# A change to a kernel

A Trainium2 kernel in Tile. Each change is traced through the code before it is run; then its result is given, and at the end why.

## The inputs

From the reference program:

~~~python
D_MODEL = 1024
BATCH = 1
SEQ = 256
DEPTH = 4
DEC_BATCH = 1
DEC_SEQ = 64
PAST_LEN = 256
CHUNK = 64
N_MIXERS = 3
N_RET = (DEPTH + 2) // 3
N_POOL = (DEPTH + 1) // 3
N_ATT = DEPTH // 3
D_FF = 2816
EPS = 1e-6
RET_HEADS = 4
RET_DK = D_MODEL // RET_HEADS
RET_DV = 2 * D_MODEL // RET_HEADS
ROPE_BASE = 10000.0
POOL_WINDOWS = (2, 4, 8, 16)
POOL_GROUPS = 4
POOL_GC = D_MODEL // POOL_GROUPS
POOL_BUF = 15
ATT_HEADS = 16
ATT_HD = D_MODEL // ATT_HEADS
LEFT_CHUNKS = 8
BAND_ROWS = LEFT_CHUNKS * CHUNK
REL_MIN = -(CHUNK - 1)
REL_MAX = 256
REL_SIZE = REL_MAX - REL_MIN + 1
NEG_INF = -1e30
kernel_name = 'hybrid_streaming_encoder_step'
F32 = jnp.float32
_drawn_inputs = setup_inputs
def setup_inputs(seed: int = 0) -> dict:
    key = jax.random.key(seed)
    ks = jax.random.split(key, 26)
    def nrm(k, shape, scale):
        return jax.random.normal(k, shape, F32) * scale
    wc = min(BAND_ROWS, PAST_LEN)
    d = D_MODEL
    return {
        'x_prompt': nrm(ks[0], (BATCH, SEQ, d), 1.0),
        'x_sample': nrm(ks[1], (DEC_BATCH, DEC_SEQ, d), 1.0),
        'c_prompt': nrm(ks[2], (BATCH, d), 1.0),
        'c_sample': nrm(ks[3], (DEC_BATCH, d), 1.0),
        'state_ret': nrm(ks[4], (N_RET, DEC_BATCH, RET_HEADS, RET_DK, RET_DV), 0.5),
        'state_pool': nrm(ks[5], (N_POOL, DEC_BATCH, POOL_BUF, d), 1.0),
        'cache_att_k': nrm(ks[6], (N_ATT, DEC_BATCH, wc, ATT_HEADS, ATT_HD), 1.0),
        'cache_att_v': nrm(ks[7], (N_ATT, DEC_BATCH, wc, ATT_HEADS, ATT_HD), 1.0),
        'norm_g': 1.0 + nrm(ks[8], (DEPTH, 3, d), 0.02),
        'ada_w': nrm(ks[9], (DEPTH, d, 9 * d), 0.5 * d ** -0.5),
        'ada_b': nrm(ks[10], (DEPTH, 9 * d), 0.02),
        'ffn1_w_in': nrm(ks[11], (DEPTH, d, 2 * D_FF), d ** -0.5),
        'ffn1_w_out': nrm(ks[12], (DEPTH, D_FF, d), D_FF ** -0.5),
        'ffn2_w_in': nrm(ks[13], (DEPTH, d, 2 * D_FF), d ** -0.5),
        'ffn2_w_out': nrm(ks[14], (DEPTH, D_FF, d), D_FF ** -0.5),
        'ret_w_in': nrm(ks[15], (N_RET, d, 6 * d), d ** -0.5),
        'ret_w_out': nrm(ks[16], (N_RET, 2 * d, d), (2 * d) ** -0.5),
        'ret_gn_g': 1.0 + nrm(ks[17], (N_RET, RET_HEADS, RET_DV), 0.02),
        'pool_w': nrm(ks[18], (N_POOL, POOL_GROUPS, POOL_GC, POOL_GC), POOL_GC ** -0.5),
        'pool_b': nrm(ks[19], (N_POOL, d), 0.02),
        'pool_scale': 1.0 + nrm(ks[20], (N_POOL, d), 0.02),
        'att_w_qkv': nrm(ks[21], (N_ATT, d, 3 * d), d ** -0.5),
        'att_w_o': nrm(ks[22], (N_ATT, d, d), d ** -0.5),
        'att_q_g': 1.0 + nrm(ks[23], (N_ATT, ATT_HD), 0.02),
        'att_k_g': 1.0 + nrm(ks[24], (N_ATT, ATT_HD), 0.02),
        'att_rel_bias': nrm(ks[25], (N_ATT, ATT_HEADS, REL_SIZE), 0.5),
    }
def setup_inputs(seed=0):
    import zlib
    import numpy as np
    out = dict(_drawn_inputs(seed))
    spreads = {}
    factors = {'cache_att_k': 2.8, 'ret_gn_g': 8.0, 'pool_b': 4.746, 'pool_scale': 8.0, 'att_q_g': 8.0}
    for name, (base, spread) in spreads.items():
        noise = np.random.default_rng([zlib.crc32(name.encode()), seed]).standard_normal(out[name].shape)
        drawn = base * np.exp(spread * noise) if base else spread * noise
        out[name] = __import__('jax').numpy.asarray(drawn.astype(out[name].dtype))
    for name, factor in factors.items():
        out[name] = (out[name] * factor).astype(out[name].dtype)
    return out
~~~

## The kernel

This version passes the check below. Parts that the changes do not touch are left out, as marked.

~~~python
import heapq
from collections import deque
from contextlib import ExitStack
import numpy as np
import concourse.bass as bass
import concourse.tile as tile
from concourse import mybir
from concourse._compat import with_exitstack
F32 = mybir.dt.float32
F32R = mybir.dt.float32r
I32 = mybir.dt.int32
AF = mybir.ActivationFunctionType
ALU = mybir.AluOpType
AX = mybir.AxisListType
PSUM = bass.MemoryType.PSUM
P = 128
D = 1024
KT = D // P
NP_, NS = 256, 64
NT = NP_ + NS
SEQS = ((0, NP_), (NP_, NT))
TOKT = ((0, 128), (128, 256), (256, 320))
NB = NT + 2
# ... lines 24 to 26 left out
FT = DFF // P
EPS = 1e-6
RH, RDK, RDV = 4, 256, 512
WINDOWS = (2, 4, 8, 16)
NBUF = 15
NPAIR = 8
HD = 64
REL_MIN, REL_MAX = -63, 256
NEG = -1e30
GAMMA = [1.0 - 2.0 ** (-5.0 - h) for h in range(RH)]
# ... lines 37 to 46 stand in the diff
def sub_tiles(kind, layer):
    j = layer // 3
    out = []
    if kind in ("ffn1", "ffn2"):
        wi, wo = kind + "_w_in", kind + "_w_out"
        for m in range(FT):
            for kt in range(KT):
                out.append((wi, layer, kt, m * P))
                out.append((wi, layer, kt, DFF + m * P))
        for m in range(KT):
            for kt in range(FT):
                out.append((wo, layer, kt, m * P))
    elif kind == "ret":
        for h in range(RH):
            for base, n, w in ((0, 2, RDK), (D, 2, RDK), (2 * D, 4, RDV), (4 * D, 4, RDV)):
# ... lines 62 to 68 stand in the diff
                for m in range(2):
                    out.append(("pool_w", (j, g), kt, m * P))
    else:
        for hp, part in att_columns():
# ... lines 73 to 89 stand in the diff
        starts.append(n)
        n += len(sub_tiles(kind, layer)) // 8
    return starts, n
def ada_plan(subs):
    starts, total = chunk_starts(subs)
    due, room = {}, [0.0] * total
    for n, (kind, layer) in enumerate(subs):
        w_in = {"ffn1": 44, "ffn2": 44, "ret": 48, "att": 24, "pool": 0}[kind]
        due[3 * n + 2] = starts[n] + w_in
        if n + 1 < len(subs):
# ... lines 100 to 102 left out
        for c in range(size):
            if 3 <= c < size - 2:
                room[starts[n] + c] = (ROOM_IN if c < w_in else ROOM_OUT)[kind[:3]]
# ... lines 106 to 117 left out
    at = 1.0
    for i, v in enumerate(on_pe):
        rest = min((due[u] - 2 - at) / (KT / PE_STEP * (k + 1)) for k, u in enumerate(on_pe[i:]))
        for kt in range(0, KT, PE_STEP):
            plan.setdefault(int(at), []).append(("a", v, kt))
            at += max(0.0, rest)
    return plan
def ada_layout(subs):
    return {v: what for todo in ada_plan(subs).values() for what, v, _ in todo} | {0: "a", 1: "a"}
class Consts:
    def __init__(self):
        self.at, self.parts, self.n = {}, [], 0
    def add(self, name, a):
        a = np.asarray(a, np.float32).reshape(P, -1)
        self.at[name] = (self.n, self.n + a.shape[1])
        self.parts.append(a)
        self.n += a.shape[1]
def constants():
# ... lines 136 to 142 left out
    own = (np.arange(P) >= NP_ - NPOOL + P) & (np.arange(P) < NT - NPOOL + P)
# ... lines 144 to 146 left out
def tables():
    c = Consts()
    half = RDK // 2
    inv = np.float32(10000.0) ** (-np.arange(half, dtype=np.float32) / np.float32(half))
    ang = np.arange(NT, dtype=np.float32)[None, :] * inv.astype(np.float32)[:, None]
# ... lines 152 to 161 left out
    c.add("qdec", np.broadcast_to(g ** (np.arange(NS) + 1.0)[None, None, :], (P, RH, NS)))
    return c
def windows():
    out = np.zeros((P, 4, 448))
    for g, w in enumerate(WINDOWS):
# ... lines 167 to 171 left out
        for i in range(NS):
# ... lines 173 to 176 left out
            out[first + NT + 1, g, c] = min(i + 1, w) / w - 1.0
    return out.astype(np.float32)
CONSTS, TABLES = constants(), tables()
class Stream:
    def __init__(self, k, subs):
        self.k, self.nc = k, k.nc
        self.plan = ada_plan(subs)
        _, self.total = chunk_starts(subs)
        self.units = [("a", 1, kt) for kt in range(KT)]
        self.units += [("a", 0, kt) for kt in range(6)] + [("m", 0)] + [("a", 0, kt) for kt in range(6, 8)]
        self.units += [("m", c) for c in range(1, min(AHEAD, self.total))]
        for n in range(self.total):
            todo = self.plan.get(n, [])
            if n + AHEAD < self.total:
                self.units.append(("m", n + AHEAD))
            self.units += [("a", v, i + kt) for what, v, i in todo if what == "a" for kt in range(PE_STEP)]
# ... lines 193 to 196 left out
        self.chunk, self.pos = -1, 8
        for _ in range(NRAW):
            self.load()
    def load(self):
        if self.next_load >= len(self.units):
            return
        u = self.units[self.next_load]
        self.next_load += 1
        t = self.k.raw.tile([P, 1024], F32, tag="raw", name="raw")
        src = self.k.wmain[u[1]] if u[0] == "m" else self.k.wada[u[1], u[2]]
        self.nc.sync.dma_start(out=t, in_=src)
        self.loaded.append((u, t))
# ... lines 209 to 218 left out
    def split_lo(self, c):
        if c < self.total:
            hi, t = self.split_t[c]
            lo = self.k.split.tile([P, 1024], F32R, tag="lo", name="lo")
            self.nc.vector.tensor_tensor(out=lo, in0=t, in1=hi.bitcast(F32), op=ALU.subtract)
            self.load()
            self.split_t[c][1] = lo
    def next_tile(self):
        return self.next_tiles(1)
    def next_tiles(self, n):
        if self.pos == 8:
            self.split_t.pop(self.chunk, None)
            self.chunk += 1
            self.pos = 0
            self.split_hi(self.chunk + AHEAD)
            self.k.tick()
            for what, v, i in self.plan.get(self.chunk, []):
# ... lines 236 to 243 stand in the diff
        hi, lo = self.split_t[self.chunk]
        s = slice(self.pos * P, (self.pos + n) * P)
        self.pos += n
        return hi[:, s], lo[:, s]
class Kernel:
    def __init__(self, ctx, tc, a, subs):
        self.tc, self.nc, self.a = tc, tc.nc, a
        self.subs = subs
# ... lines 252 to 258 stand in the diff
        self.mod = ctx.enter_context(tc.tile_pool(name="mod", bufs=4))
        self.small = ctx.enter_context(tc.tile_pool(name="small", bufs=2))
        self.twin = ctx.enter_context(tc.tile_pool(name="twin", bufs=NTWIN))
        self.wide = ctx.enter_context(tc.tile_pool(name="wide", bufs=NWIDE))
        self.mm = ctx.enter_context(tc.tile_pool(name="mm", bufs=2, space=PSUM))
        self.wk = ctx.enter_context(tc.tile_pool(name="wk", bufs=3, space=PSUM))
        self.adap = ctx.enter_context(tc.tile_pool(name="adap", bufs=1, space=PSUM))
        def load(name, shape):
            t = one.tile(shape, F32, tag=name, name=name)
            self.nc.sync.dma_start(out=t, in_=a[name])
# ... lines 269 to 274 stand in the diff
        cst = load("cst", [P, CONSTS.n])
# ... lines 276 to 281 stand in the diff
                lo, hi = TABLES.at[name]
                ap = tab[:, lo:hi]
                return ap.rearrange("p (a b) -> p a b", b=dims[1]) if dims else ap
            self.cos, self.sin = const("cos"), const("sin")
# ... lines 286 to 292 stand in the diff
        self.rx = one.tile([P, NPOOL], F32, tag="rx", name="rx")
        self.acc = one.tile([P, 384], F32, tag="acc", name="acc")
        self.cpad = one.tile([P, KT, 32], F32, tag="cpad", name="cpad")
        nc.vector.memset(self.rx, 1.0)
        nc.vector.memset(self.acc, 0.0)
        nc.vector.memset(self.cpad, 0.0)
        self.modv = {}
        self.ada_ps = None
    def mm3(self, out, hi, lo, xh, xl, start, stop):
        t = self.nc.tensor
        t.matmul(out=out, lhsT=hi, rhs=xh, start=start, stop=False)
# ... lines 304 to 318 stand in the diff
        return self.wide.tile([P, NT], F32, tag="wide", name=name)
    def parts(self, src):
        t = self.twins("part", F32R)
        hi, lo = t[:, 0, 0:NT], t[:, 1, 0:NT]
        self.nc.scalar.activation(out=hi, in_=src, func=AF.Copy)
        self.nc.vector.tensor_tensor(out=lo, in0=src, in1=hi.bitcast(F32), op=ALU.subtract)
        return hi, lo
    def parts_later(self, src, done):
        t = self.twins("part", F32R)
        hi, lo = t[:, 0, 0:NT], t[:, 1, 0:NT]
# ... lines 329 to 332 left out
        self.at(1, rest)
# ... lines 334 to 346 left out
    def at(self, delay, f):
        self.queued += 1
        heapq.heappush(self.queue, (self.now + delay, self.queued, f))
    def after_norm(self, delay, f):
        self.at(max(delay, self.rx_at - self.now), f)
    def tick(self):
        self.now += 1
        while self.queue and self.queue[0][0] <= self.now:
# ... lines 355 to 358 left out
    def ada_pe(self, v, kts):
        nc = self.nc
        for kt in kts:
            if kt == 0:
                self.ada_ps = self.adap.tile([P, 256], F32, tag="ada", name="ada")
            t = self.stream.take(("a", v, kt))
# ... lines 365 to 367 left out
            self.stream.load()
        if kts[-1] == KT - 1:
            tr = self.small.tile([P, KT, 32], F32, tag="adat", name="adat", bufs=1)
# ... lines 371 to 373 left out
    def ada_dve(self, v, i):
# ... lines 375 to 377 left out
        t = self.stream.take(("d", v, i))
        for s in range(2):
            nc.vector.scalar_tensor_tensor(out=self.junk, in0=t, scalar=1.0, in1=self.cb[:, s], op0=ALU.mult,
                                           op1=ALU.mult, accum_out=self.modv[v][:, i, s:s + 1])
        self.stream.load()
        if i == KT - 1:
            self.ada_end(v, self.modv[v], self.modv[v])
    def ada_end(self, v, o, src):
# ... lines 386 to 389 left out
        kind = self.subs[n][0]
# ... lines 391 to 396 left out
    def operand_hi(self, n, t):
        g = self.modv[3 * n + 1]
        for s, (b, e) in enumerate(SEQS):
            self.nc.scalar.activation(out=self.xh[:, t, b:e], in_=self.x[:, t, b:e], func=AF.Copy,
                                      scale=g[:, t, s:s + 1])
    def operand_lo(self, n, t):
        g = self.modv[3 * n + 1]
        for s, (b, e) in enumerate(SEQS):
# ... lines 405 to 407 left out
    def square(self, t):
        sq = self.acc if t == 0 else self.single("sq")
        self.nc.scalar.activation(out=sq[:, 0:NT], in_=self.x[:, t, :], func=AF.Square)
        return sq
    def add_square(self, t, sq):
        if t:
            self.nc.vector.tensor_tensor(out=self.acc[:, 0:NT], in0=self.acc[:, 0:NT], in1=sq[:, 0:NT], op=ALU.add)
    def shift_columns(self, n):
        nc = self.nc
        b = self.modv[3 * n]
        nc.scalar.activation(out=self.xh[:, :, NT:NB], in_=b, func=AF.Copy)
        nc.vector.tensor_tensor(out=self.xl[:, :, NT:NB], in0=b, in1=self.xh[:, :, NT:NB].bitcast(F32), op=ALU.subtract)
    def rstd(self, cols):
        ps = self.wk.tile([P, 512], F32, tag="wk", name="stat")
        for k, (b, e) in enumerate(cols):
            self.nc.tensor.matmul(out=ps[:, k:k + 1], lhsT=self.acc[:, b:e], rhs=self.ones, start=True, stop=True)
        m = self.small.tile([P, 3], F32, tag="m3", name="m3")
        self.nc.vector.tensor_scalar(out=m, in0=ps[:, 0:3], scalar1=1.0 / D, scalar2=EPS, op0=ALU.mult, op1=ALU.add)
        return self.rsqrt(m, 3)
    def begin(self):
        nc = self.nc
        st = {}
        def stat():
            st["y"] = self.rstd(tuple((P * k, P * k + P) for k in range(3)))
        def spread():
            y = st["y"]
            ps = self.wk.tile([P, 512], F32, tag="wk", name="rps")
            for k, (b, e) in enumerate(TOKT):
# ... lines 436 to 444 stand in the diff
        g = self.modv[3 * n + 2] if gain is None else gain
        for s, (b, e) in enumerate(SEQS):
            nc.vector.scalar_tensor_tensor(out=self.x[:, m, b:e], in0=ps[:, b:e], scalar=g[:, m, s:s + 1],
                                           in1=self.x[:, m, b:e], op0=ALU.mult, op1=ALU.add)
        self.after_residual(n, m)
    def after_residual(self, n, m):
        if n + 1 == len(self.subs):
            self.nc.scalar.dma_start(out=self.a["yt"][:, m], in_=self.x[:, m])
            return
# ... lines 454 to 458 left out
        self.unfinished = rest
        if m == KT - 1:
            self.finish_operand()
        else:
            self.at(1, self.finish_operand)
    def finish_operand(self):
        f, self.unfinished = self.unfinished, None
        if f is not None:
            f()
    def project(self, ps, ncol=NB):
        for kt in range(KT):
            hi, lo = self.stream.next_tile()
# ... lines 471 to 476 left out
        return [t[:, i] for i in range(n)]
    def shifted(self, t, func=AF.Identity):
        for s, (b, e) in enumerate(SEQS):
            self.nc.scalar.activation(out=t[:, b:e], in_=t[:, b:e], func=func, bias=t[:, NT + s:NT + s + 1])
        return t
    def ffn(self, n):
        nc = self.nc
        hid = []
        def evac(ps):
# ... lines 486 to 492 stand in the diff
        self.begin()
        for m in range(FT):
            ps = self.banks()
            for kt in range(KT):
                for i in range(2):
                    hi, lo = self.stream.next_tile()
                    self.mm3(ps[:, i, 0:NB], hi, lo, self.xh[:, kt, 0:NB], self.xl[:, kt, 0:NB], kt == 0, kt == KT - 1)
            self.after_norm(1, lambda ps=ps: evac(ps))
        for m in range(KT):
            po = self.bank()
            for kt in range(FT):
                hi, lo = self.stream.next_tile()
                if m == 0 and kt == 0:
                    if n + 1 < len(self.subs):
                        self.shift_columns(n + 1)
                if kt >= len(hid):
                    self.flush()
                h, l = hid[kt]
                self.mm3(po[:, 0:NT], hi, lo, h, l, kt == 0, kt == FT - 1)
            self.residual(n, m, po)
    def retention(self, n, layer):
        nc, a, j = self.nc, self.a, layer // 3
        with self.tc.tile_pool(name=f"ret{n}", bufs=2) as rp:
            y1 = [None] * (4 * RH)
# ... lines 517 to 523 stand in the diff
        vt = rp.tile([P, 3, RDV], F32, tag="vt", name="vt", bufs=1)
        kd = rp.tile([P, 3, RDK], F32, tag="kd", name="kd", bufs=1)
        sd = rp.tile([P, 448], F32, tag="sd", name="sd", bufs=1)
        qd = rp.tile([P, 2, NS], F32, tag="qd", name="qd", bufs=1)
        mv = self.small.tile([P, 3, 2], F32, tag="mv", name="mv")
        def wk():
            return self.wk.tile([P, 512], F32, tag="wk", name="wk")
        def linear(ps, dst):
            dst += [self.shifted(t) for t in self.normed(ps)]
        def gated(ps):
            g.extend(self.shifted(t, AF.Silu) for t in self.normed(ps))
        def rotate(z):
            z0, z1 = (t[:, 0:NT] for t in z)
            r = self.twins("rot")
            r0, r1 = r[:, 0, 0:NT], r[:, 1, 0:NT]
# ... lines 539 to 548 left out
        def k_rows(ts):
            ps = wk()
            for i, t in enumerate(ts):
                b, e = TOKT[t]
                for d in range(2):
                    nc.tensor.transpose(out=ps[0:e - b, 256 * i + P * d:256 * i + P * d + P], in_=k[d][:, b:e],
                                        identity=self.ident)
            for i, t in enumerate(ts):
                for b, e, o in halves(t):
                    nc.scalar.activation(out=kd[o:o + e, t, :], in_=ps[b:e, 256 * i:256 * i + 256], func=AF.Copy,
                                         scale=self.kdec[b:e, h, t:t + 1])
        def v_rows(t):
            b, e = TOKT[t]
            ps = wk()
            for i in range(4):
                nc.tensor.transpose(out=ps[0:e - b, P * i:P * i + P], in_=v[i][:, b:e], identity=self.ident)
            for b, e, o in halves(t):
                nc.scalar.activation(out=vt[o:o + e, t, :], in_=ps[b:e, :], func=AF.Copy)
        def scores():
            ps = wk()
# ... lines 569 to 576 left out
            for d in range(2):
                nc.vector.tensor_tensor(out=qd[:, d], in0=q[d][:, NP_:NT], in1=self.qdec[:, h, :], op=ALU.mult)
        def attend(t):
            if t == 0:
                nc.vector.memset(mv, 1.0)
            r = TOKT[t][1] - TOKT[t][0]
            ps = wk()
            pairs = (((sd[:, 0:128], vt[:, 0]),), ((sd[:, 128:256], vt[:, 0]), (sd[:, 256:384], vt[:, 1])),
                     ((qd[:, 0], s0[:, 0]), (qd[:, 1], s0[:, 1]), (sd[0:NS, 384:448], vt[0:NS, 2])))[t]
            for i, (w, x) in enumerate(pairs):
                nc.tensor.matmul(out=ps[0:r, :], lhsT=w, rhs=x, start=i == 0, stop=i == len(pairs) - 1)
            o.append(ps)
            st = self.small.tile([P, 6], F32, tag="bn", name="bn")
            nc.vector.bn_stats(out=st[0:r], in_=ps[0:r, :])
            nc.vector.bn_aggr(out=mv[0:r, t, :], in_=st[0:r])
        def group_norm():
# ... lines 593 to 597 left out
            for t, (b, e) in enumerate(TOKT):
                r = e - b
                u = rp.tile([P, RDV], F32, tag="on", name="on", bufs=3)
# ... lines 601 to 603 left out
        def gate(i):
            ps = wk()
            for t, (b, e) in enumerate(TOKT):
                nc.tensor.transpose(out=ps[:, b:e], in_=on[t][0:e - b, P * i:P * i + P],
                                    identity=self.ident[0:e - b, 0:e - b])
            c = 16 * j + 4 * h + i
            y = self.single("y")
            nc.vector.scalar_tensor_tensor(out=y, in0=ps[:, 0:NT], scalar=self.vecs[:, c:c + 1], in1=g[i][:, 0:NT],
                                           op0=ALU.mult, op1=ALU.mult)
            y1[4 * h + i] = self.parts(y)
        def state_prompt(d):
            ps = wk()
            for t in range(2):
                nc.tensor.matmul(out=ps, lhsT=kd[:, t, P * d:P * d + P], rhs=vt[:, t], start=t == 0, stop=t == 1)
            st = rp.tile([P, RDV], F32, tag="st", name="st", bufs=3)
            nc.scalar.activation(out=st, in_=ps, func=AF.Copy)
            nc.gpsimd.dma_start(out=a["ret_p"][j, h, d], in_=st)
        def state_sample():
            ps = [wk(), wk()]
# ... lines 623 to 625 left out
            for d in range(2):
                st = rp.tile([P, RDV], F32, tag="st", name="st", bufs=3)
                nc.vector.scalar_tensor_tensor(out=st, in0=s0[:, d], scalar=float(GAMMA[h] ** 64), in1=ps[d],
                                               op0=ALU.mult, op1=ALU.add)
                nc.gpsimd.dma_start(out=a["ret_s"][j, h, d], in_=st)
        def columns(f):
            ps = self.banks()
            for i in range(2):
                self.project(ps[:, i])
            self.after_norm(1, lambda: f(ps))
        s0 = None
# ... lines 637 to 673 stand in the diff
            if kt == nk - 1:
                self.residual(n, m, ps[m])
    def pooling(self, n, layer):
        nc, a = self.nc, self.a
        v = nc.vector
        cols = ((0, P), (P, 2 * P), (NPOOL - P, NPOOL))
        with self.tc.tile_pool(name=f"pool{n}", bufs=1) as pp:
            def one(name, shape):
                return pp.tile(shape, F32, tag=name, name=name)
            g, b = self.modv[3 * n + 1], self.modv[3 * n]
            win = one("win", [P, 4, 448])
            nc.gpsimd.dma_start(out=win, in_=a["win"])
            buf = one("buf", [P, KT, 16])
            nc.gpsimd.dma_start(out=buf, in_=a["buf"])
            nc.scalar.activation(out=self.xh[:, :, NB:NPOOL], in_=buf, func=AF.Copy)
            v.tensor_tensor(out=self.xl[:, :, NB:NPOOL], in0=buf, in1=self.xh[:, :, NB:NPOOL].bitcast(F32),
                            op=ALU.subtract)
            gain, add = one("gain", [P, KT, 2]), one("add", [P, KT, 2])
            rows = one("rows", [P, KT, 2, NBUF])
            for s, (_, e) in enumerate(SEQS):
                v.tensor_tensor(out=gain[:, :, s], in0=self.modv[3 * n + 2][:, :, s], in1=self.vecs[:, 40:48],
                                op=ALU.mult)
# ... lines 696 to 705 stand in the diff
                        c = 4 * q + 2 * i + kt
                        for t, (c0, c1) in enumerate(cols):
                            self.mm3(ps[t, q][:, 256 * i:256 * i + 256], self.xh[:, c, c0:c1], self.xl[:, c, c0:c1],
                                     hi, lo, kt == 0, kt == 1)
                if q == 0:
                    y = self.rstd(cols)
                    v.tensor_tensor(out=y[:, 2:3], in0=y[:, 2:3], in1=self.own, op=ALU.mult)
                    v.tensor_tensor(out=y[:, 2:3], in0=y[:, 2:3], in1=self.rest, op=ALU.add)
                    for m in range(KT):
                        for s, (c0, c1) in enumerate(SEQS):
                            nc.gpsimd.tensor_scalar(out=self.x[:, m, c0:c1], in0=self.x[:, m, c0:c1],
                                                    scalar1=add[:, m, s:s + 1], scalar2=None, op0=ALU.add)
            if n + 1 < len(self.subs):
                self.shift_columns(n + 1)
            for t in range(3):
                nc.scalar.activation(out=u[t][:, 0:512], in_=ps[t, 0], func=AF.Copy, scale=y[:, t:t + 1])
# ... lines 722 to 728 stand in the diff
                self.residual(n, m, po, gain)
            rp = self.wk.tile([P, 512], F32, tag="wk", name="rps")
            for t, (c0, c1) in enumerate(TOKT):
                o = c0 - cols[t][0]
                nc.tensor.matmul(out=rp[:, c0:c1], lhsT=y[:, t:t + 1].to_broadcast([P, P]),
                                 rhs=self.ident[:, o:o + c1 - c0], start=True, stop=True)
            full = [P, KT, NBUF]
            for s, (_, e) in enumerate(SEQS):
                r = rows[:, :, s]
                v.tensor_tensor(out=r, in0=r, in1=rp[:, None, e - NBUF:e].to_broadcast(full), op=ALU.mult)
                v.tensor_tensor(out=r, in0=r, in1=g[:, :, s:s + 1].to_broadcast(full), op=ALU.mult)
                v.tensor_tensor(out=r, in0=r, in1=b[:, :, s:s + 1].to_broadcast(full), op=ALU.add)
            nc.gpsimd.dma_start(out=a["pool_o"], in_=rows)
    def attention(self, n, layer):
# ... lines 743 to 753 stand in the diff
        fb, fs, ck, cv, vt, pr, pt = (None,) * 7
        z = {}
        def start():
            nonlocal fb, fs, ck, cv, vt, pr, pt
            fb = ap.tile([P, 2, 384], F32, tag="fb", name="fb")
            nc.gpsimd.dma_start(out=fb, in_=a["fb"][:, hp])
            nc.gpsimd.memset(fb[0:64, :, 320:384], NEG)
            fs = ap.tile([P, NT], F32, tag="fs", name="fs")
            nc.gpsimd.dma_start(out=fs, in_=a["fs"][:, hp])
            ck = ap.tile([P, NP_], F32, tag="ck", name="ck")
            nc.gpsimd.dma_start(out=ck, in_=a["ckt"][:, hp])
            vt = ap.tile([P, 3, P], F32, tag="vt", name="vt")
            pr = ap.tile([P, 1088], F32, tag="pr", name="pr")
            pt = [ap.tile([P, 384], F32, tag=f"pt{e}", name="pt", bufs=1) for e in range(3)]
        def old_values():
            nonlocal cv
            cv = ap.tile([P, 2, P], F32, tag="cv", name="cv")
            nc.gpsimd.dma_start(out=cv, in_=a["cv"][:, :, P * hp:P * hp + P])
        def wk():
            return self.wk.tile([P, 512], F32, tag="wk", name="wk")
        def linear(ps, names):
            sq = self.twins("sq") if names == "qk" else None
            for i, (t, name) in enumerate(zip(self.normed(ps), names)):
                z[name] = self.shifted(t)[:, 0:NT]
                if name == "v":
                    nc.gpsimd.dma_start(out=a["v_o"][hp], in_=z[name])
                else:
                    z[name + "2"] = sq[:, i]
                    nc.scalar.activation(out=z[name + "2"][:, 0:NT], in_=z[name], func=AF.Square)
        def stats():
            ps = wk()
            for i, s in enumerate(("q2", "k2")):
                for t, (b, e) in enumerate(TOKT):
# ... lines 787 to 789 left out
                                         start=True, stop=True)
            m = self.small.tile([P, 12], F32, tag="m12", name="m12")
            ts(out=m, in0=ps[:, 0:12], scalar1=1.0 / HD, scalar2=EPS, op0=ALU.mult, op1=ALU.add)
            y = z["y"] = self.rsqrt(m, 12)
            rq = z["rq"] = self.small.tile([P, 6], F32, tag="rq", name="rq")
            ts(out=rq, in0=y[:, 0:6], scalar1=HD ** -0.5, scalar2=None, op0=ALU.mult)
        def v_rows():
            ps = wk()
            for t, (b, e) in enumerate(TOKT):
# ... lines 799 to 804 stand in the diff
                r = e - b
                w = z["y"][0:r, 6 + 2 * t:8 + 2 * t]
                for i in range(2):
                    nc.tensor.matmul(out=ps[64 * i:64 * i + 64, b:e], lhsT=w[:, i:i + 1].to_broadcast([r, 64]),
                                     rhs=self.ident[0:r, 0:r], start=True, stop=True)
            t = self.twins("keys")
            kn, kq = t[:, 0, 0:NT], t[:, 1, 0:NT]
            nc.vector.scalar_tensor_tensor(out=kn, in0=z["k"], scalar=self.vecs[:, 49:50], in1=ps[:, 0:NT],
                                           op0=ALU.mult, op1=ALU.mult)
            ts(out=kq, in0=kn, scalar1=self.vecs[:, 48:49], scalar2=None, op0=ALU.mult)
            nc.gpsimd.dma_start(out=a["k_o"][hp], in_=kn)
            z["kq"] = kq
            ts(out=ck, in0=ck, scalar1=self.vecs[:, 48:49], scalar2=None, op0=ALU.mult)
        def softmax(parts):
# ... lines 819 to 821 left out
            for i, p in enumerate(parts):
# ... lines 823 to 825 left out
            for i, p in enumerate(parts):
# ... lines 827 to 829 left out
        def prompt_scores():
            q, k = z["q"], z["kq"]
            parts = []
            for e in range(2):
                ps = wk()
# ... lines 835 to 837 left out
                for t, (b, f) in enumerate(((0, 128), (128, 384))):
                    p = pr[:, 384 * e + b:384 * e + f]
# ... lines 840 to 842 left out
        def sample_scores():
            ps = wk()
# ... lines 845 to 849 left out
            p = pr[:, 768:1088]
            for e in range(2):
                r = slice(64 * e, 64 * e + 64)
                scored(p[r], ps[r, 0:NT], z["rq"][r, 4 + e:5 + e], fs[r])
            softmax([p])
        def turn(e):
            ps = wk()
            src = [pr[:, c:min(c + P, 1088)] for c in range(384 * e, min(384 * e + 384, 1088), P)]
            for i, p in enumerate(src):
                r = p.shape[1]
                nc.tensor.transpose(out=ps[0:r, P * i:P * i + P], in_=p, identity=self.ident)
            if e < 2:
                nc.scalar.activation(out=pt[e], in_=ps[:, 0:384], func=AF.Copy)
            else:
                nc.scalar.activation(out=pt[e][:, 0:256], in_=ps[:, 0:256], func=AF.Copy)
                nc.scalar.activation(out=pt[e][0:NS, 256:384], in_=ps[0:NS, 256:384], func=AF.Copy)
        def values():
            ps = wk()
            for e in range(2):
                r = slice(64 * e, 64 * e + 64)
                s = pt[2].rearrange("p (t x) -> p t x", t=3)[:, :, 64 * e:64 * e + 64]
                for out, pairs in ((ps[r, 0:128], ((vt[:, 0, r], pt[e][:, 0:128]),)),
                                   (ps[r, 128:256], ((vt[:, 0, r], pt[e][:, 128:256]), (vt[:, 1, r], pt[e][:, 256:384]))),
                                   (ps[r, 256:320], ((cv[:, 0, r], s[:, 0]), (cv[:, 1, r], s[:, 1]),
                                                     (vt[0:NS, 2, r], s[0:NS, 2])))):
# ... lines 875 to 880 stand in the diff
                self.project(ps[:, i])
            self.after_norm(1, lambda: linear(ps, names))
# ... lines 883 to 899 stand in the diff
    k.ada_pe(1, range(KT))
    for t in range(KT):
        k.operand_hi(0, t)
        k.operand_lo(0, t)
    k.ada_pe(0, range(0, 6))
    k.stream.split_hi(0)
    k.stream.split_lo(0)
    k.ada_pe(0, range(6, 8))
    k.shift_columns(0)
    for c in range(1, AHEAD):
# ... lines 910 to 917 stand in the diff
        elif kind == "ret":
            k.retention(n, layer)
        elif kind == "pool":
            k.pooling(n, layer)
        else:
            k.attention(n, layer)
@with_exitstack
def kernel_body(ctx, tc, a, subs=SUBS):
    with tc.manual_schedule():
        build(ctx, tc, a, subs)
def feature_major(v, n):
    return np.ascontiguousarray(np.asarray(v).reshape(n, KT, P).transpose(2, 0, 1))
def lay_out(inputs, subs=SUBS):
    i = {k: np.asarray(v) for k, v in inputs.items()}
    f = np.float32
    tiles = [t for kind, layer in subs for t in sub_tiles(kind, layer)]
    wmain = np.empty((len(tiles) // 8, P, 8, P), f)
    for n, (w, j, kt, col) in enumerate(tiles):
        wmain[n // 8, :, n % 8] = i[w][j][kt * P:(kt + 1) * P, col:col + P]
    wmain = wmain.reshape(-1, P, 1024)
    nv = 3 * len(subs)
    wada = np.empty((nv, KT, P, 1024), f)
    layout = ada_layout(subs)
    for v in range(nv):
        w = i["ada_w"][v // 9][:, (v % 9) * D:(v % 9 + 1) * D]
        if layout[v] == "a":
            wada[v] = w.reshape(KT, P, KT, 4, 32).transpose(0, 1, 3, 2, 4).reshape(KT, P, 1024)
        else:
            wada[v] = w.reshape(D, KT, P).transpose(1, 2, 0)
# ... lines 947 to 951 left out
    fs = fb[0:NS, :, 0:NT].reshape(NS, NPAIR, 2, NT)
    qg, kg = i["att_q_g"][0], i["att_k_g"][0]
    vecs = np.concatenate([
        feature_major(i["ret_gn_g"].reshape(4, D), 4).reshape(P, 32),
# ... lines 956 to 959 left out
    return {
        "wmain": wmain, "wada": wada,
        "xt": x.reshape(NT, KT, P).transpose(2, 1, 0),
        "ct": c.reshape(2, KT, P).transpose(2, 1, 0),
        "cb": np.broadcast_to(c[None], (P, 2, D)),
        "norm_gt": feature_major(i["norm_g"].reshape(3 * DEPTH, D), 3 * DEPTH)[..., None],
        "ada_bt": feature_major(i["ada_b"].reshape(9 * DEPTH, D), 9 * DEPTH)[..., None],
# ... lines 967 to 969 left out
        "s0": i["state_ret"][:, 0].reshape(2, RH, 2, P, RDV).transpose(0, 1, 3, 2, 4),
        "win": windows(),
        "buf": np.concatenate([i["state_pool"][0, 0], np.zeros((1, D), f)]).reshape(16, KT, P).transpose(2, 1, 0),
        "ckt": i["cache_att_k"][0, 0].reshape(NP_, NPAIR, P).transpose(2, 1, 0),
        "cv": i["cache_att_v"][0, 0].reshape(2, P, D).transpose(1, 0, 2),
        "fb": fb.reshape(P, NPAIR, 2, 384),
        "fs": fs.transpose(2, 0, 1, 3).reshape(P, NPAIR, NT),
    }
OUTS = {
    "yt": (P, KT, NT),
    "ret_p": (2, RH, 2, P, RDV),
    "ret_s": (2, RH, 2, P, RDV),
    "pool_o": (P, KT, 2, NBUF),
    "k_o": (NPAIR, P, NT),
    "v_o": (NPAIR, P, NT),
}
def kernel(**inputs):
# ... lines 987 to 1000 left out
    y = got["yt"].transpose(2, 1, 0).reshape(NT, D)
    ko = got["k_o"].transpose(2, 0, 1).reshape(NT, 16, HD)
    vo = got["v_o"].transpose(2, 0, 1).reshape(NT, 16, HD)
    pool = got["pool_o"].transpose(2, 3, 1, 0).reshape(2, NBUF, D)
    c = np.ascontiguousarray
    return (c(y[None, :NP_]), c(y[None, NP_:]),
            got["ret_p"].reshape(2, 1, RH, RDK, RDV), got["ret_s"].reshape(2, 1, RH, RDK, RDV),
            c(pool[None, 0:1]), c(pool[None, 1:2]),
            c(ko[None, None, :NP_]), c(vo[None, None, :NP_]), c(ko[None, None, NP_:]), c(vo[None, None, NP_:]))
~~~

## The check

Each version is built for the chip and then run in the instruction-level simulator with its race detector on. The run must end, and the outputs must be finite and agree with the reference within bounds. A version can fail by a data race, a semaphore race, a deadlock, NaN or inf, wrong values, a read of memory that it has not written, or a refusal by the build. The simulator fills memory that was never written with NaN and refuses most reads of bytes that still belong to an earlier tile. Tile gives a tile its slot at its first write; tiles of one tag take their slots in the order in which the code first writes them, while other ready work may be reordered; a deadlock over slots is found when the kernel is built. The race detector takes semaphore waits and drains, with what follows from them, as order. Queue order serves between TensorE's matmuls and transposes, except in the row-tile case below; on another engine it does not order a compute instruction's write after an earlier compute instruction's read, whatever the distance. It also counts as data races, when nothing orders them, two engines on one PSUM bank and 32-partition quadrant, reads included; two matmuls from different row tiles of one tiling mode into one bank and quadrant; and two Pool instructions in which different Q7 cores both read or both write the same 16 partitions, the cores being counted from each operand's start partition. A wait on an engine's compute instruction covers its earlier compute instructions. Most reads of SBUF or PSUM bytes last written under another tensor's name are refused, padding included.

## Change 1, to the kernel above

~~~diff
--- before.py
+++ after.py
@@ -37,10 +37,19 @@
 SUBS = []
 for _i in range(DEPTH):
     SUBS += [("ffn1", _i), (("ret", "pool", "att")[_i % 3], _i), ("ffn2", _i)]
-PE_STEP=1
-ROOM_IN = {"ffn": 0.4, "ret": 0.1, "poo": 0.0, "att": 0.0}
-ROOM_OUT = {"ffn": 0.6, "ret": 0.4, "poo": 0.0, "att": 0.3}
+PE_STEP = 1
+ROOM_IN = {"ffn": 0.4, "ret": 0.2, "poo": 0.0, "att": 0.0}
+ROOM_OUT = {"ffn": 0.6, "ret": 0.5, "poo": 0.0, "att": 0.3}
 AHEAD = 3
+STAT_AT = 5
+SPREAD_AT = 8
+RET_DELAYS = (7, 8, 8, 4, 5, 8, 13, 2, 18, 14, 2, 20)
+ATT_EARLY = (4,)
+RET_EARLY = (9,)
+ATT_DELAYS = (3,6,8,10,12,13,14,15)
+ATT_GAP = 3
+ATT_LATE = 5
+V_DELAY = 5
 NRAW = 6
 NTWIN, NWIDE = 24, 2
 NSPLIT = AHEAD + 1
@@ -62,7 +71,7 @@
                 for m in range(n):
                     for kt in range(KT):
                         out.append(("ret_w_in", j, kt, base + h * w + m * P))
-        out += [("ret_w_out", j, kt, m * P) for m, kt in out_order(4 * RH, 12)]
+        out += [("ret_w_out", j, kt, m * P) for m, kt in out_order(4 * RH, RET_EARLY)]
     elif kind == "pool":
         for g in range(4):
             for kt in range(2):
@@ -73,17 +82,17 @@
             for base in ((0, D), (2 * D,))[part]:
                 for kt in range(KT):
                     out.append(("att_w_qkv", j, kt, base + hp * P))
-        out += [("att_w_o", j, kt, m * P) for m, kt in out_order(NPAIR, 6)]
+        out += [("att_w_o", j, kt, m * P) for m, kt in out_order(NPAIR, ATT_EARLY)]
     return out
 def out_order(nk, early):
-    out = [(m, kt) for kts in (range(early), range(early, nk)) for m in range(4) for kt in kts]
+    cuts = (0, *early, nk)
+    out = [(m, kt) for a, b in zip(cuts, cuts[1:]) for m in range(4) for kt in range(a, b)]
     return out + [(m, kt) for m in range(4, KT) for kt in range(nk)]
 def att_columns():
-    late = (NPAIR - 3, NPAIR - 2, NPAIR - 1)
     out = [(0, 0), (1, 0), (0, 1), (1, 1)]
     for hp in range(2, NPAIR):
-        out += [(hp, 0)] if hp in late else [(hp, 0), (hp, 1)]
-    return out + [(hp, 1) for hp in late]
+        out += [(hp, 0)] if hp >= ATT_LATE else [(hp, 0), (hp, 1)]
+    return out + [(hp, 1) for hp in range(ATT_LATE, NPAIR)]
 def chunk_starts(subs):
     starts, n = [], 0
     for kind, layer in subs:
@@ -236,8 +245,8 @@
                 if what == "a":
                     self.k.ada_pe(v, range(i, i + PE_STEP))
         elif self.pos == 4:
+            self.split_lo(self.chunk + AHEAD)
             self.k.tick()
-            self.split_lo(self.chunk + AHEAD)
             for what, v, i in self.plan.get(self.chunk, []):
                 if what == "d":
                     self.k.ada_dve(v, i)
@@ -252,7 +261,7 @@
         self.wmain, self.wada = a["wmain"], a["wada"]
         self.now, self.queued, self.queue = 0, 0, []
         self.rx_at = 0
-        self.unfinished, self.half = None, None
+        self.unfinished = None
         one = self.one = ctx.enter_context(tc.tile_pool(name="one", bufs=1))
         self.raw = ctx.enter_context(tc.tile_pool(name="raw", bufs=NRAW))
         self.split = ctx.enter_context(tc.tile_pool(name="split", bufs=NSPLIT))
@@ -269,6 +278,7 @@
             return t
         nc = self.nc
         self.ct = load("ct", [P, KT, 2])
+        self.stream = Stream(self, subs)
         self.x = load("xt", [P, KT, NT])
         self.norm_g = load("norm_gt", [P, 3 * DEPTH, KT, 1])
         self.ada_b = load("ada_bt", [P, 9 * DEPTH, KT, 1])
@@ -276,6 +286,8 @@
         self.ident, self.blk, self.ones = cst[:, 0:P], cst[:, P:P + 2], cst[:, P + 2:P + 3]
         self.own, self.rest = cst[:, P + 3:P + 4], cst[:, P + 4:P + 5]
         def load_late():
+            self.cb = load("cb", [P, 2, D])
+            self.at(6, lambda: nc.scalar.activation(out=self.cb, in_=self.cb, func=AF.Silu))
             tab = load("tab", [P, TABLES.n])
             self.vecs = load("vecs", [P, 52])
             def const(name, *dims):
@@ -286,7 +298,6 @@
             self.dec, self.kdec = const("dec", RH, 256), const("kdec", RH, 3)
             self.qdec = const("qdec", RH, NS)
         self.load_late = load_late
-        self.cb = one.tile([P, 2, D], F32, tag="cb", name="cb")
         self.junk = one.tile([P, D], F32, tag="junk", name="junk")
         self.xh = one.tile([P, KT, NPOOL], F32R, tag="xh", name="xh")
         self.xl = one.tile([P, KT, NPOOL], F32R, tag="xl", name="xl")
@@ -304,15 +315,12 @@
         t.matmul(out=out, lhsT=hi, rhs=xl, start=False, stop=False)
         t.matmul(out=out, lhsT=lo, rhs=xh, start=False, stop=stop)
     def banks(self):
-        self.half = None
         return self.mm.tile([P, 2, 512], F32, tag="mm", name="mm")
     def bank(self):
-        if self.half is None:
-            t = self.banks()
-            self.half = t[:, 1]
-            return t[:, 0]
-        t, self.half = self.half, None
-        return t
+        return self.banks()[:, 0]
+    def four_banks(self):
+        t = (self.banks(), self.banks())
+        return [t[i % 2][:, i // 2] for i in range(4)]
     def twins(self, name, dt=F32, n=2):
         return self.twin.tile([P, n, NB], dt, tag="twin", name=name)
     def single(self, name):
@@ -436,9 +444,9 @@
                 nc.tensor.matmul(out=ps[:, b:e], lhsT=y[:, k:k + 1].to_broadcast([P, P]), rhs=self.ident[:, 0:e - b],
                                  start=True, stop=True)
             nc.vector.tensor_copy(out=self.rx[:, 0:NT], in_=ps[:, 0:NT])
-        self.at(5, stat)
-        self.at(8, spread)
-        self.rx_at = self.now + 8
+        self.at(STAT_AT, stat)
+        self.at(SPREAD_AT, spread)
+        self.rx_at = self.now + SPREAD_AT
     def residual(self, n, m, ps, gain=None):
         nc = self.nc
         self.finish_operand()
@@ -486,7 +494,7 @@
             g, u = self.normed(ps)
             self.shifted(g, AF.Silu)
             self.shifted(u)
-            self.at(1, lambda: combine(g[:, 0:NT], u[:, 0:NT]))
+            self.at(2, lambda: combine(g[:, 0:NT], u[:, 0:NT]))
         def combine(g, u):
             nc.vector.tensor_tensor(out=u, in0=u, in1=g, op=ALU.mult)
             self.parts_later(u, hid.append)
@@ -517,7 +525,7 @@
             self.begin()
             for h in range(RH):
                 self.retention_head(rp, j, h, y1)
-            self.out_projection(n, 4 * RH, 12, y1)
+            self.out_projection(n, 4 * RH, RET_EARLY, y1)
     def retention_head(self, rp, j, h, y1):
         nc, a = self.nc, self.a
         q, k, v, g, o, on = [], [], [], [], [], []
@@ -637,37 +645,37 @@
         def load_state():
             nonlocal s0
             s0 = rp.tile([P, 2, RDV], F32, tag="s0", name="s0", bufs=1)
-            nc.gpsimd.dma_start(out=s0, in_=a["s0"][j, h])
+            (nc.gpsimd if h else nc.sync).dma_start(out=s0, in_=a["s0"][j, h])
         self.at(12, load_state)
         for z in (q, k):
             columns(lambda ps, z=z: linear(ps, z))
             self.after_norm(1, lambda z=z: rotate(z))
-        self.at(7, lambda: k_rows((0, 1)))
-        self.at(8, scores)
-        self.at(9, lambda: k_rows((2,)))
+        self.at(RET_DELAYS[0], lambda: k_rows((0, 1)))
+        self.at(RET_DELAYS[1], scores)
+        self.at(RET_DELAYS[2], lambda: k_rows((2,)))
         for _ in range(2):
             columns(lambda ps: linear(ps, v))
         for t in range(3):
-            self.at(4 + t, lambda t=t: v_rows(t))
-            self.at(7 + t, lambda t=t: attend(t))
-        self.at(9, group_norm)
+            self.at(RET_DELAYS[3] + t, lambda t=t: v_rows(t))
+            self.at(RET_DELAYS[4] + t, lambda t=t: attend(t))
+        self.at(RET_DELAYS[5], group_norm)
         last = h == RH - 1
         for i in range(4):
-            self.at(13 + (1 if last else 2) * i, lambda i=i: gate(i))
+            self.at(RET_DELAYS[6] + (1 if last else RET_DELAYS[7]) * i, lambda i=i: gate(i))
         for d in range(2):
-            self.at(18 + d if last else 14 + 2 * d, lambda d=d: state_prompt(d))
-        self.at(20, state_sample)
+            self.at(RET_DELAYS[8] + d if last else RET_DELAYS[9] + RET_DELAYS[10] * d, lambda d=d: state_prompt(d))
+        self.at(RET_DELAYS[11], state_sample)
         for _ in range(2):
             columns(gated)
     def out_projection(self, n, nk, early, operands):
-        ps = {}
+        ps = dict(enumerate(self.four_banks()))
         for i, (m, kt) in enumerate(out_order(nk, early)):
             hi, lo = self.stream.next_tile()
             if i == 0 and n + 1 < len(self.subs):
                 self.shift_columns(n + 1)
             if operands[kt] is None:
                 self.flush()
-            if kt == 0:
+            if kt == 0 and m >= 4:
                 ps[m] = self.bank()
             h, l = operands[kt]
             self.mm3(ps[m][:, 0:NT], hi, lo, h, l, kt == 0, kt == nk - 1)
@@ -696,10 +704,11 @@
                 v.tensor_tensor(out=add[:, :, s], in0=gain[:, :, s], in1=self.vecs[:, 32:40], op=ALU.mult)
                 nc.scalar.activation(out=rows[:, :, s], in_=self.x[:, :, e - NBUF:e], func=AF.Copy)
             u = [one(f"u{t}", [P, D]) for t in range(3)]
-            ps = {}
+            four = self.four_banks()
+            ps = {(t, 0): four[t] for t in range(3)} | {(0, 1): four[3]}
             for q in range(2):
-                for t in range(3):
-                    ps[t, q] = (self.wk.tile([P, 512], F32, tag="wk", name="pm") if q == 1 and t else self.bank())
+                if q == 1:
+                    ps |= {(t, 1): self.wk.tile([P, 512], F32, tag="wk", name="pm") for t in (1, 2)}
                 for i in range(2):
                     for kt in range(2):
                         hi, lo = self.stream.next_tiles(2)
@@ -722,7 +731,7 @@
             for t in range(3):
                 v.tensor_scalar(out=u[t][:, 512:D], in0=ps[t, 1], scalar1=y[:, t:t + 1], scalar2=None, op0=ALU.mult)
             for m in range(KT):
-                po = self.bank()
+                po = self.wk.tile([P, 512], F32, tag="wk", name="pw") if m % 2 else self.bank()
                 for t, (w0, w1, b0, b1) in enumerate(((0, 256, 0, 256), (256, 384, 128, 256), (384, 448, 256, 320))):
                     nc.tensor.matmul(out=po[:, b0:b1], lhsT=u[t][:, P * m:P * m + P], rhs=win[:, m // 2, w0:w1],
                                      start=t != 1, stop=t != 0)
@@ -743,11 +752,12 @@
         nc, a = self.nc, self.a
         with self.tc.tile_pool(name=f"att{n}", bufs=2) as ap:
             o1 = [None] * NPAIR
+            self.chain = 0
             self.begin()
             pairs = [self.attention_pair(ap, hp, o1) for hp in range(NPAIR)]
             for hp, part in att_columns():
                 pairs[hp][part]()
-            self.out_projection(n, NPAIR, 6, o1)
+            self.out_projection(n, NPAIR, ATT_EARLY, o1)
     def attention_pair(self, ap, hp, o1):
         nc, a = self.nc, self.a
         ts = nc.vector.tensor_scalar
@@ -799,6 +809,7 @@
                 nc.tensor.transpose(out=ps[0:e - b, P * t:P * t + P], in_=z["v"][:, b:e], identity=self.ident)
             nc.scalar.activation(out=vt[:, 0:2].rearrange("p a b -> p (a b)"), in_=ps[:, 0:256], func=AF.Copy)
             nc.scalar.activation(out=vt[0:NS, 2], in_=ps[0:NS, 256:384], func=AF.Copy)
+            meet()
         def keys():
             ps = wk()
             for t, (b, e) in enumerate(TOKT):
@@ -875,6 +886,10 @@
                     for i, (w, x) in enumerate(pairs):
                         nc.tensor.matmul(out=out, lhsT=w, rhs=x, start=i == 0, stop=i == len(pairs) - 1)
             o1[hp] = self.parts(ps[:, 0:NT])
+        def meet():
+            z["met"] = z.get("met", 0) + 1
+            if z["met"] == 2:
+                self.at(1, values)
         def columns(names):
             ps = self.banks()[:, 0:len(names)]
             for i in range(len(names)):
@@ -883,17 +898,18 @@
         def first():
             start()
             columns("qk")
-            for delay, f in ((4, stats), (7, keys), (9, prompt_scores), (10, sample_scores), (11, old_values), (13, lambda: turn(0)),
-                             (14, lambda: turn(1)), (15, lambda: turn(2)), (17, values)):
-                self.at(delay, f)
+            self.chain = max(self.now, self.rx_at - 1, self.chain + ATT_GAP)
+            steps = (stats, keys, prompt_scores, sample_scores, lambda: turn(0), lambda: turn(1), lambda: turn(2), meet)
+            self.at(self.chain - self.now + 6, old_values)
+            for delay, f in zip(ATT_DELAYS, steps):
+                self.at(self.chain - self.now + delay, f)
         def second():
             columns("v")
-            self.at(5, v_rows)
+            self.at(V_DELAY, v_rows)
         return first, second
 def build(ctx, tc, a, subs=SUBS):
     k = Kernel(ctx, tc, a, subs)
     nc = k.nc
-    k.stream = Stream(k, subs)
     nc.scalar.activation(out=k.cpad[:, :, 0:2], in_=k.ct, func=AF.Silu)
     for t in range(KT):
         k.add_square(t, k.square(t))
@@ -910,8 +926,6 @@
         k.stream.split_hi(c)
         k.stream.split_lo(c)
     k.load_late()
-    nc.gpsimd.dma_start(out=k.cb, in_=a["cb"])
-    nc.scalar.activation(out=k.cb, in_=k.cb, func=AF.Silu)
     for n, (kind, layer) in enumerate(subs):
         if kind in ("ffn1", "ffn2"):
             k.ffn(n)
~~~

### Trace

1. Hunks in order.
 - ROOM values change; STAT_AT, SPREAD_AT and the RET/ATT delay constants are added.
 - `out_order` takes tuples: `ret` cuts at 9, attention at 4. `att_columns` is driven by ATT_LATE = 5.
 - In `next_tiles`, `split_lo` now precedes `tick`.
 - `Stream` is built inside `Kernel.__init__`. `cb` is loaded in `load_late` on the sync queue, with its Silu at tick 6.
 - `bank()` takes a whole mm tile. `four_banks` takes both mm slots (4 PSUM banks).
 - `combine` comes one tick later.
 - Retention: attend, `group_norm` and `k_rows((2,))` come earlier; the `s0` load of head 0 moves to sync.
 - `out_projection` and pooling use `four_banks`; odd pooling outputs use tag `wk`.
 - Attention: delays count from `self.chain`, and `values` starts through `meet`. Tags involved are `wk` (3 slots), `pt0..pt2` (1 each), and `vt`, `pr`, `fb` and `rq` (2 each).

2. Stream construction. `self.k.raw`, `self.k.wmain` and `self.k.wada` are set before the new line, and `load` uses only those and its own fields. Nothing is missing.

3. Could `ada_dve` read `cb` before Silu? `load_late` runs at now = 0, and each chunk ticks twice (pos 8 and pos 4), so tick 6 falls in chunk 2. `if 3 <= c < size - 2` gives no room before chunk 3. The placement loop is left out; what is printed supports the order.

4. Layout versus consumption. `out_order(nk, early)` feeds both `sub_tiles` and `out_projection` with the same tuples. With (9,) and nk = 16, m = 0..3 take kt 0..8, then 9..15, then m = 4..7 take all 16. `att_columns` also serves both sides: `hp >= 5` matches the old late set.

5. `four_banks`. ps[0], ps[2] are the halves of one tile, ps[1], ps[3] those of the other. Each half is its own bank, so four open groups do not clear each other's bits. The last column's evacuation is due one tick later, and `next_tile` ticks before the first matmul. m = 4 takes a new slot after residuals 0 and 2 are emitted. In pooling, (0,0),(2,0) and (1,0),(0,1) fill mm, while `stat` and then two `pm` tiles use wk. The q = 0 and q = 1 copies precede the first `bank()` and the first `pw`. Mm stays at 4 banks, wk 3, adap 1: eight in all.

6. Retention. With head start R, v_rows(t) is at R+20+t and attend(t) at R+21+t. The wk writes run attend0, v_rows1, attend1, v_rows2, attend2, while attends hold slots until `group_norm` at R+24. Does this exceed three? v_rows tiles are released by ACT into `vt`, whose head-long slot is already held, so at most two attends plus one v_rows are live, then three attends. Reuse out of turn is needed. The ffn needs it too: 22 normed tiles and 22 long-held `part` tiles pass through 24 twin slots. Old `kd` and `vt` readers (state_sample at R+12) precede the new writes at R+15 and R+20.

7. FFN. evac comes at +1, combine at +3, the rest at +4; an m lasts 4 ticks. At m = 21 there are 21 held parts, a normed twin and the new part: 23 of 24.

8. Attention clock. Let `begin` run at T, so rx_at = T+8. A q/k column pair is 2 chunks = 4 ticks, a v column 2 ticks. first(0) ends at T+4, first(1) at T+8, second(0) at T+10, second(1) at T+12, first(2) at T+16, second(2) at T+18. `self.chain = max(self.now, self.rx_at - 1, self.chain + ATT_GAP)` gives T+7, T+10, T+16 for pairs 0, 1, 2, and later T+22, 28, 34, 38, 42.

9. Does `rq` (two slots) cycle? It lives from chain+3 to chain+10. Chain differences over two pairs are 9, 12, 12, 12, 10, 8, all at least 7, so stats(hp+2) follows sample_scores(hp). `pr` lives from chain+8 to chain+14 and also fits.

10. Does `pt`, with one slot per e, cycle? Pair 0: turns at T+19, 20, 21 and meet at T+22. Its v_rows ran at T+15, so that meet is the second one, and `self.at(1, values)` puts values(0) at T+23. Pair 1: `ATT_DELAYS` puts turn(0) at T+22 and turn(1) at T+23. So turn(0) of pair 1 is written before values(0). Its ACT copy into `pt0` must wait until values(0) has read the old `pt0`. That alone is harmless if values(0) can still get a wk tile.

11. Who holds wk then? At T+22 turn(0) of pair 1 takes a wk tile. keys(2) takes one too, but DVE frees it without `pt` or `vt`. At T+23 the heap orders by `queued`: turn(1) of pair 1 was queued at T+8, v_rows(2) at T+18 (second(2) ends there, V_DELAY = 5), and values(0) only at T+22. So wk is written in the order turn(1) of pair 1, v_rows(2), values(0).

12. Can any of the three be freed first?
 - turn(0) of pair 1: freed by `activation(out=pt[e], in_=ps[:, 0:384])` into `pt0`, whose only slot is held until values(0).
 - turn(1) of pair 1: the same with `pt1`.
 - v_rows(2): freed by the copies into `vt` of pair 2. The two `vt` slots belong to pairs 0 (T+15) and 1 (T+17), and are read only in values(0) and values(1).
 
 All three wk slots therefore wait on values, and values(0) first writes a fourth wk tile. Tiles of one tag are first written in code order, so values(0) cannot overtake. Reordering ACT copies does not help, since each lacks its own destination slot.

13. Did the earlier delays avoid this? There, values(0) was at T+4+17 = T+21 and turn(0) of pair 1 at T+8+13 = T+21, with values(0) queued first. The `pt` slots were free in time; the `meet` step and the gap of 3 removed that.

14. Forecast. The heap body is partly left out, but the printed key `(self.now + delay, self.queued, f)` fixes the order. The slot cycle among wk, `pt0`, `pt1` and `vt` is independent of engine timing, and slot cycles are found at build. No earlier certain fault emerged, so a deadlock is expected first.

Verdict before the run: it deadlocks (chance of passing: 7 in 100).

### Result

The version deadlocked.

~~~text
DeadlockException: Deadlock detected!
Tile cv_16701 (needed by I-16702, InstDMACopy from kernel.py::781) is waiting for a slot of tag 'cv' (without tag= or offset=, a tile's tag is its name) of pool 'att7' (bufs=2); all of that tag's slots are held by cv_16335, cv_16464.
Tile pt_16119 (needed by I-16700, InstActivation from kernel.py::873) is waiting for a slot of tag 'pt0' of pool 'att7' (bufs=1); all of that tag's slots are held by pt_16046.
Tile wk_16741 (needed by I-16742, InstMatmult from kernel.py::887) is waiting for a slot of tag 'wk' (without tag= or offset=, a tile's tag is its name) of pool 'wk' (bufs=3); all of that tag's slots are held by wk_16696, wk_16730, wk_16735.
Tile raw_16780 (needed by I-16781, InstDMACopy from kernel.py::216) is waiting for a slot of tag 'raw' (without tag= or offset=, a tile's tag is its name) of pool 'raw' (bufs=6); all of that tag's slots are held by raw_16395, raw_16446, raw_16462, raw_16535, raw_16640, raw_16694.
If the tiles on a line above must be live at the same time, raise bufs= for their tag or give some of them another tag.
  line 1011, in kernel: with tile.TileContext(nc) as tc:
~~~

## Trying a fix

Steps 10 to 12 found this: wk_16741 is for values(0); its holders are turn(0) of pair 1, blocked on pt0 (pt_16119 behind pt_16046), turn(1) and v_rows(2). The extra tick in `self.at(1, values)` sets it off; values must precede the next pair's turn(0).

~~~diff
--- before.py
+++ after.py
@@ -890,5 +890,5 @@
             z["met"] = z.get("met", 0) + 1
             if z["met"] == 2:
-                self.at(1, values)
+                values()
         def columns(names):
             ps = self.banks()[:, 0:len(names)]
~~~

values(0) now comes at T+22, queued before turn(0) of pair 1, ahead of old_values(2) and v_rows(2). Later values at T+25, 31, 37, 43, 49, 53, 57 precede the turns at T+28, 34, 40, 46, 50, 54. Every wk tile can then drain. The cv load of pair 7 at T+48 still waits for values(5) at T+49, which does not need it. Hidden lines and the new modulation plan remain the main risk. Chance of passing: 82 in 100.

The patched version passed the check.

The patched version passed, so the cycle is gone and no second fault showed; it was not run on a chip. Calling `values()` inside `meet` cures the fault and keeps the chain and delays, giving up the tick between `meet` and `values`. The cause's "values must precede the next pair's turn(0)" is too strong: `values` needs a free wk slot. The `cv` load of pair 7 could come after T+49 as well.

## Why change 1 failed

The deciding rule comes from the checker's text: tiles of one tag are first written in code order. `values` therefore cannot overtake wk tiles whose evacuations need the `pt0`, `pt1` and `vt` slots that it releases. Before the change, the fixed delay of 17 queued `values` of pair 0 ahead of pair 1's `turn(0)` at the same tick, so the one slot of each `pt` tag was enough.

On a chip. The build stops while the instructions are being ordered, so no program exists and nothing reaches a chip.

The trace in hindsight. Steps 10 to 12 decided it and hold. The instruction numbers of the waiting tiles in the message fit the heap key in step 14, although the heap body is partly left out. Steps 2, 3 and 7 rest partly on left-out lines, and the results do not test them directly. Step 12 also named `pt1` and `vt`, which the message does not list; the likely reason is that those copies stand behind the blocked `pt0` copy on ScalarE. In the patched version pair 2's `v_rows` comes at T+23, after `values` of pair 0 has released a `vt` slot.

To carry over. When a change retimes queued steps that share a PSUM tag, list the tag's writes in order up to the step that releases each SBUF slot that other steps wait for. Check that the tiles ahead of that step whose evacuations need a slot it releases do not together hold every slot of the PSUM tag.
